# A change to a kernel

A Trainium2 kernel in raw Bass for eight cores. Each change is traced through the code before it is run; then its result is given, and at the end why.

## The inputs

From the reference program:

~~~python
D_MODEL = 1024
BATCH = 8
SEQ = 2048
DEPTH = 2
DEC_BATCH = 128
DEC_SEQ = 4
PAST_LEN = 16384
PAGE_SIZE = 128
EXPAND = 2
D_MIX = EXPAND * D_MODEL
D_A = D_MIX // 2
D_B = D_MIX - D_A
N_HEADS_A = 8
HEAD_DIM_A = D_A // N_HEADS_A
N_HEADS_B = 8
CONV_A_W = 31
CONV_B_W = 3
D_IN = 3 * D_A + 4 * D_B
RMS_EPS = 1e-6
LN_EPS = 1e-5
kernel_name = "hybrid_conformer_shortconv_decode_step"
def setup_inputs(seed: int = 0) -> dict:
    key = jax.random.key(seed)
    ks = jax.random.split(key, 14)
    f32 = jnp.float32
    x_prompt = jax.random.normal(ks[0], (BATCH, SEQ, D_MODEL), f32)
    x_sample = jax.random.normal(ks[1], (DEC_BATCH, DEC_SEQ, D_MODEL), f32)
    state_conv_a = 0.5 * jax.random.normal(ks[2], (DEPTH, DEC_BATCH, CONV_A_W - 1, D_A), f32)
    state_conv_b = 0.5 * jax.random.normal(ks[3], (DEPTH, DEC_BATCH, CONV_B_W - 1, D_B), f32)
    norm_g = 1.0 + 0.02 * jax.random.normal(ks[4], (DEPTH, D_MODEL), f32)
    w_in = jax.random.normal(ks[5], (DEPTH, D_MODEL, D_IN), f32) * D_MODEL ** -0.5
    conv_a_w = jax.random.normal(ks[6], (DEPTH, CONV_A_W, D_A), f32) * CONV_A_W ** -0.5
    conv_a_b = 0.01 * jax.random.normal(ks[7], (DEPTH, D_A), f32)
    ln_a_g = 1.0 + 0.02 * jax.random.normal(ks[8], (DEPTH, D_A), f32)
    ln_a_b = 0.01 * jax.random.normal(ks[9], (DEPTH, D_A), f32)
    conv_b_w = jax.random.normal(ks[10], (DEPTH, CONV_B_W, D_B), f32) * CONV_B_W ** -0.5
    w_out = jax.random.normal(ks[11], (DEPTH, D_MIX, D_MODEL), f32) * D_MIX ** -0.5
    final_g = 1.0 + 0.02 * jax.random.normal(ks[12], (D_MODEL,), f32)
    return {"x_prompt": x_prompt, "x_sample": x_sample,
            "state_conv_a": state_conv_a, "state_conv_b": state_conv_b,
            "norm_g": norm_g, "w_in": w_in, "conv_a_w": conv_a_w, "conv_a_b": conv_a_b,
            "ln_a_g": ln_a_g, "ln_a_b": ln_a_b, "conv_b_w": conv_b_w, "w_out": w_out,
            "final_g": final_g}
~~~

## The kernel

This version passes the check below. Parts that the changes do not touch are left out, as marked.

~~~python
from contextlib import ExitStack
import numpy as np
import concourse.bass as bass
import concourse.mybir as mybir
from concourse.bass_utils import run_bass_kernel_spmd
F32 = mybir.dt.float32
BF16 = mybir.dt.bfloat16
AF = mybir.ActivationFunctionType
ALU = mybir.AluOpType
N_CORES = 8
D = 1024
DEPTH = 2
SEQ = 2048
NS = 16
DS = 4
NSD = NS * DS
T = SEQ + NSD
KC = 8
WA = 31
WB = 3
RMS_EPS = 1e-6
LN_EPS = 1e-5
BLOCKS = [(0, 424), (424, 424), (848, 424), (1272, 424), (1696, 416)]
NB = len(BLOCKS)
BW = 424
NPL = SEQ - BLOCKS[-1][0]
NW = 10
HP = 16
HQ = NPL // 2
QN = SEQ // 2
UQ = HP + QN
UHN = (WA - 1) * NS
USW = NS * (WA - 1 + DS)
NM = 4
NT = 8
RW = BW + 4 * (NM - 1)
NR = 2
NSQ = 4
VHN = (WB - 1) * NS
VSW = NS * (WB - 1 + DS)
K_SAME = 12
RELAX_INPLACE = False
class Res:
    __slots__ = ("name", "w", "r")
    def __init__(self, name):
        self.name = name
        self.w = None
        self.r = []
class Op:
    __slots__ = ("eng", "fn", "deps", "idx", "sig", "cnt", "chan", "name")
class Prog:
    ENGS = ("pe", "act", "dve", "pool", "sp")
    def __init__(self):
        self.ops = {e: [] for e in self.ENGS}
        self.chan_ops = {}
    def op(self, eng, fn, reads=(), writes=(), chan=None, name="", relaxed=()):
        if not RELAX_INPLACE:
            relaxed = ()
        o = Op()
        o.eng, o.fn, o.chan, o.name = eng, fn, chan, name
        o.sig = False
        o.cnt = 0
        o.idx = len(self.ops[eng])
        deps = set()
        for r in reads:
            if r.w is not None and not (r in relaxed and r.w.eng == eng and r.w.chan is None):
                deps.add(r.w)
        for w in writes:
            rel = w in relaxed
            if w.w is not None and not (rel and w.w.eng == eng and w.w.chan is None):
                deps.add(w.w)
            for x in w.r:
                if not (rel and x.eng == eng and x.chan is None):
                    deps.add(x)
        deps.discard(o)
        keep = []
        for d in deps:
            if d.chan is None and chan is None and d.eng == eng:
                if eng == "pe":
                    continue
                if o.idx - d.idx > K_SAME:
                    continue
            keep.append(d)
            d.sig = True
        o.deps = keep
        for r in reads:
            r.r.append(o)
        for w in writes:
            w.w = o
            w.r = []
        self.ops[eng].append(o)
        if chan is not None:
            self.chan_ops.setdefault(chan, []).append(o)
        return o
# ... lines 95 to 134 left out
def build_nc():
    nc = bass.Bass("TRN2", target_bir_lowering=False)
    P = Prog()
    es = ExitStack()
    def din(name, shape, dt=F32):
        return nc.dram_tensor(name, list(shape), dt, kind="ExternalInput").ap()
    def dout(name, shape, dt=F32):
        return nc.dram_tensor(name, list(shape), dt, kind="ExternalOutput").ap()
# ... lines 143 to 159 left out
    def sb(name, shape, dt):
        return es.enter_context(nc.sbuf_tensor(name, list(shape), dt))
    x_sb = sb("x_sb", [128, KC, T], F32)
# ... lines 163 to 168 left out
    rep = sb("rep", [128, NR, NT, RW], BF16)
# ... lines 170 to 175 left out
    NTH, NSZ, NRR = 2, 6, 2
    th_t = sb("th_t", [128, NTH, BW], F32)
    sz_t = sb("sz_t", [128, NSZ, BW], F32)
    rstd_t = sb("rstd_t", [128, 3, BW], F32)
    rr_t = rstd_t
# ... lines 181 to 192 left out
    vecs = sb("vecs_sb", [128, 72], F32)
# ... lines 194 to 196 left out
    psum = es.enter_context(nc.psum_tensor("ps", [128, 8, 512], F32))
    R = Res
    x_r = [[R(f"x{k}_{b}") for b in range(NB)] for k in range(KC)]
# ... lines 200 to 203 left out
    rep_r = [R(f"rep{i}") for i in range(NR)]
# ... lines 205 to 213 left out
    th_r = [R(f"th{i}") for i in range(NTH)]
    sz_r = [R(f"sz{i}") for i in range(NSZ)]
    rstd_r = [R("rstd0"), R("rstd1"), R("rstd2")]
    rr_r = rstd_r
# ... lines 218 to 222 left out
    vecs_r, cmat_r, cwa_r, cwb_r = R("vecs"), R("cmat"), R("cwa"), R("cwb")
# ... lines 224 to 226 left out
    bank_r = [R(f"bank{i}") for i in range(8)]
    class Rot:
        def __init__(self, ids):
            self.ids = list(ids)
            self.i = 0
        def next(self):
            v = self.ids[self.i % len(self.ids)]
            self.i += 1
            return v
# ... lines 236 to 240 left out
    def chan(name):
        chans.append(name)
        return name
# ... lines 244 to 251 left out
    ch_copy = chan("copy")
    def bank(i, n):
        return psum[:, i, 0:n]
    for b, (c0, n) in enumerate(BLOCKS):
# ... lines 256 to 264 left out
    def w_out_of(l, kk0):
        wseq.extend(w_out_r[l, kk0 + kk] for kk in range(4))
# ... lines 267 to 275 left out
    wstate = {"loaded": 0, "next": 0, "dead": 0}
    def w_load(n, gate=()):
        for _ in range(n):
            i = wstate["loaded"]
            if i >= len(wseq) or i >= wstate["dead"] + NW:
                return
            s = i % NW
            P.op("pool", (lambda e, i=i, s=s: e.dma_start(out=wsl[:, s, :], in_=wseq[i])),
                 reads=list(gate), writes=[w_r[s]], chan=ch_w[s], name=f"wload{i}")
            wstate["loaded"] += 1
    def w_get(k):
        start = wstate["next"]
        wstate["next"] += k
        w_load(start + k - wstate["loaded"])
        assert wstate["loaded"] >= start + k
        return [(start + i) % NW for i in range(k)]
    def w_free(n):
        wstate["dead"] += n
    def mm_group(bk, n, pairs, reads):
        def fn(e):
            ins = None
            for i, (l_, r_) in enumerate(pairs):
                ins = e.matmul(bank(bk, n), lhsT=l_, rhs=r_, start=(i == 0), stop=(i == len(pairs) - 1))
            return ins
        P.op("pe", fn, reads=reads, writes=[bank_r[bk]])
    def proj(slot, b, bk, by_k=False):
        c0, n = BLOCKS[b]
        if by_k:
            for k in range(KC):
                P.op("pe", (lambda e, k=k: e.matmul(bank(bk, n), lhsT=wsl[:, slot, k * 128:(k + 1) * 128], rhs=h_sb[:, k, c0:c0 + n],
                                                    start=(k == 0), stop=(k == KC - 1))),
                     reads=[w_r[slot], h_r[k][b]], writes=[bank_r[bk]])
            return
        mm_group(bk, n, [(wsl[:, slot, k * 128:(k + 1) * 128], h_sb[:, k, c0:c0 + n]) for k in range(KC)],
                 reads=[w_r[slot]] + [h_r[k][b] for k in range(KC)])
    def rms_sq(b, bk):
        c0, n = BLOCKS[b]
        for kp in range(4):
            s = rot_sq.next()
            P.op("act", (lambda e, s=s, kp=kp: e.activation(
                out=sq[:, s, :, 0:n], in_=x_sb[:, 2 * kp:2 * kp + 2, c0:c0 + n], func=AF.Square)),
                reads=[x_r[2 * kp][b], x_r[2 * kp + 1][b]], writes=[sq_r[s]])
            def fn(e, s=s, kp=kp):
                ins = None
                for i in range(2):
                    ins = e.matmul(bank(bk, n), lhsT=ones_s[:], rhs=sq[:, s, i, 0:n],
                                   start=(kp == 0 and i == 0), stop=(kp == 3 and i == 1))
                return ins
            P.op("pe", fn, reads=[sq_r[s], ones_r], writes=[bank_r[bk]])
    def rms_stats(b, bk):
        c0, n = BLOCKS[b]
        rms_sq(b, bk)
        rs = rot_rr.next()
        P.op("act", (lambda e: e.activation(out=rr_t[:, rs, 0:n], in_=bank(bk, n), func=AF.Ln, bias=RMS_EPS)),
             reads=[bank_r[bk]], writes=[rr_r[rs]])
        P.op("act", (lambda e: e.activation(out=rr_t[:, rs, 0:n], in_=rr_t[:, rs, 0:n], func=AF.Exp, scale=-0.5)),
             reads=[rr_r[rs]], writes=[rr_r[rs]])
        return rs
    def rms_apply(gcol0, b, rs, ks=range(KC)):
        c0, n = BLOCKS[b]
        for k in ks:
            P.op("dve", (lambda e, k=k: e.scalar_tensor_tensor(
                out=h_sb[:, k, c0:c0 + n], in0=x_sb[:, k, c0:c0 + n], scalar=vecs[:, gcol0 + k:gcol0 + k + 1],
                in1=rr_t[:, rs, 0:n], op0=ALU.mult, op1=ALU.mult)),
                reads=[x_r[k][b], rr_r[rs], vecs_r], writes=[h_r[k][b]])
    def final_apply(b, rs, ks=range(KC)):
        c0, n = BLOCKS[b]
        for k in ks:
            P.op("dve", (lambda e, k=k: e.scalar_tensor_tensor(
                out=x_sb[:, k, c0:c0 + n], in0=x_sb[:, k, c0:c0 + n], scalar=vecs[:, 64 + k:65 + k],
                in1=rr_t[:, rs, 0:n], op0=ALU.mult, op1=ALU.mult)),
                reads=[x_r[k][b], rr_r[rs], vecs_r], writes=[x_r[k][b]])
            if k % 2:
                P.op("sp", (lambda e, k=k: e.dma_start(out=y_fm[:, k - 1:k + 1, c0:c0 + n], in_=x_sb[:, k - 1:k + 1, c0:c0 + n])),
                     reads=[x_r[k - 1][b], x_r[k][b]], chan=ch_out[k // 2])
    def out_block(b, slots, next_bank, hook=None):
        c0, n = BLOCKS[b]
        for m in range(KC):
            bk = next_bank()
            pairs = [(wsl[:, slots[kk], m * 128:(m + 1) * 128], y_sb[:, kk, c0:c0 + n]) for kk in range(4)]
            mm_group(bk, n, pairs, reads=[w_r[s] for s in slots] + [y_r[kk][b] for kk in range(4)])
            P.op("dve", (lambda e, bk=bk, m=m: e.tensor_tensor(
                out=x_sb[:, m, c0:c0 + n], in0=x_sb[:, m, c0:c0 + n], in1=bank(bk, n), op=ALU.add)),
                reads=[bank_r[bk], x_r[m][b]], writes=[x_r[m][b]])
            if hook is not None:
                hook(m)
    def a_head_prep(l, j):
        s = j % 2
        P.op("dve", (lambda e: e.tensor_tensor(
            out=wc[:, s, :, :].rearrange("r a (c p) -> r a c p", p=2),
            in0=cmat[:, 128:160].rearrange("r (c p) -> r c p", p=2).unsqueeze(1).broadcast_to([128, NM * NT, 16, 2]),
            in1=cw_a[:, j, :].rearrange("r (a p) -> r a p", p=2).unsqueeze(2).broadcast_to([128, NM * NT, 16, 2]), op=ALU.mult)),
            reads=[cmat_r, cwa_r], writes=[wc_r[s]])
    def a_hist_load(l, j):
        P.op("sp", (lambda e: e.dma_start(out=hista[:, j % 2, :], in_=hist_a_d[:, l, j])), writes=[hista_r[j % 2]], chan=ch_hista[j % 2])
    def a_hist(l, j):
        P.op("dve", (lambda e: e.tensor_scalar_mul(out=usam[:, 0:UHN], in0=hista[:, j % 2, 0:UHN], scalar1=2.0)),
             reads=[hista_r[j % 2]], writes=[uh_r])
    def a_samp(j, hf):
        t0 = 32 * hf
        def win(e):
            u = usam[:, t0:t0 + 32]
            return bass.AP(u.tensor, u.offset, [list(u.ap[0]), [NS, WA], [1, 32]])
        P.op("pool", (lambda e: e.tensor_tensor(
            out=prod[:, :, :], in0=win(e), in1=hista[:, j % 2, UHN:UHN + WA].unsqueeze(2).broadcast_to([128, WA, 32]), op=ALU.mult)),
            reads=[us_r, uh_r, hista_r[j % 2]], writes=sq_r[0:3])
        n = WA
        while n > 2:
            h = (n + 1) // 2
            P.op("pool", (lambda e, n=n, h=h: e.tensor_tensor(
                out=prod[:, 0:n - h, :], in0=prod[:, 0:n - h, :], in1=prod[:, h:n, :], op=ALU.add)), reads=sq_r[0:3], writes=sq_r[0:3])
            n = h
        P.op("pool", (lambda e: e.tensor_tensor(out=cbs[:, t0:t0 + 32], in0=prod[:, 0, :], in1=prod[:, 1, :], op=ALU.add)),
             reads=sq_r[0:3], writes=[cbs_r])
    def st_conv(gp, banks):
        ms, rp, n = gp["j"] % 2, gp["rep"], gp["n"]
        gp["bd"] = banks
        for h in range(2):
            def fn(e, h=h):
                ins = None
                for m in range(NM):
                    for q in range(4):
                        t = 4 * h + q
                        off = 4 * (NM - 1 - m)
                        ins = e.matmul(psum[32 * q:32 * q + 32, banks[h], 0:n], lhsT=wc[:, ms, NM * t + m, :], rhs=rep[:, rp, t, off:off + n],
                                       start=(m == 0), stop=(m == NM - 1), tile_position=(0, 32 * q), skip_group_check=True)
                return ins
            P.op("pe", fn, reads=[wc_r[ms], rep_r[rp]], writes=[bank_r[banks[h]]])
        for h in range(2):
            P.op("dve", (lambda e, h=h: e.tensor_copy(cb[:, h, 0:n], bank(banks[h], n))), reads=[bank_r[banks[h]]], writes=[cb_r[h]])
        for i, s in enumerate(gp["sts"]):
            s["bd"] = banks[i]
    def st_mean(gp, i):
        s, n = gp["sts"][i], gp["n"]
        bd, single = s["bd"], len(gp["sts"]) == 1
        nb = BLOCKS[s["b"]][1]
        def fn(e):
            ins = None
            for p in ((0, 1) if single else (i,)):
                c = n * p if single else 0
                for h in range(2):
                    ins = e.matmul(psum[:, bd, c:c + n], lhsT=um[:, 2 * h + p, :], rhs=cb[:, h, 0:n],
                                   start=(h == 0 and c == 0), stop=(h == 1), skip_group_check=True)
            if single:
                ins = e.matmul(psum[:, bd, NPL:nb], lhsT=cmat16[:], rhs=cbs[:], start=False, stop=True, skip_group_check=True)
            return ins
        P.op("pe", fn, reads=cb_r + [um_r] + ([cbs_r, cm16_r] if single else []), writes=[bank_r[bd]])
        s["d2"] = i2 = rot_d2.next()
        cbc = cbias[:, s["l"] * 8 + s["j"]:s["l"] * 8 + s["j"] + 1]
        P.op("act", (lambda e: e.activation(out=d2[:, i2, 0:nb], in_=bank(bd, nb), func=AF.Square, bias=cbc)),
             reads=[bank_r[bd], cbias_r], writes=[d2_r[i2]])
    def st_var_mm(s, bk):
        nb = BLOCKS[s["b"]][1]
        mm_group(bk, nb, [(ones_v[:], d2[:, s["d2"], 0:nb])], reads=[d2_r[s["d2"]], ones_r])
        s["vb"] = bk
    def st_rstd(pair, single):
        ops = []
        if pair:
            vb, n = pair[0]["vb"], BLOCKS[pair[0]["b"]][1]
            for t, s in enumerate(pair):
                s["rstd"], s["rstd_r"] = rstd_t[:, t, 0:n], rstd_r[t]
                ops.append((rstd_t[:, t, 0:n], bank(vb + t, n), [bank_r[vb + t]], [rstd_r[t]]))
        for s in single:
            nb = BLOCKS[s["b"]][1]
            s["rstd"], s["rstd_r"] = rstd_t[:, 2, 0:nb], rstd_r[2]
            ops.append((rstd_t[:, 2, 0:nb], bank(s["vb"], nb), [bank_r[s["vb"]]], [rstd_r[2]]))
        for o, i, rd, wr in ops:
            P.op("act", (lambda e, o=o, i=i: e.activation(out=o, in_=i, func=AF.Ln, bias=LN_EPS)), reads=rd, writes=wr)
            P.op("act", (lambda e, o=o: e.activation(out=o, in_=o, func=AF.Exp, scale=-0.5)), reads=wr, writes=wr)
    def st_tt(s):
        n, bd = BLOCKS[s["b"]][1], s["bd"]
        s["tt"] = it = rot_tt.next()
        cbc = cbias[:, s["l"] * 8 + s["j"]:s["l"] * 8 + s["j"] + 1]
        P.op("dve", (lambda e: e.scalar_tensor_tensor(out=tt_t[:, it, 0:n], in0=bank(bd, n), scalar=cbc, in1=s["rstd"],
                                                      op0=ALU.add, op1=ALU.mult)),
             reads=[bank_r[bd], s["rstd_r"], cbias_r], writes=[tt_r[it]])
    def st_silu(s):
        n, it, o = BLOCKS[s["b"]][1], s["tt"], s["l"] * 8 + s["j"]
        gcol, bcol = vecs[:, 32 + o:33 + o], vecs[:, 48 + o:49 + o]
        P.op("act", (lambda e: e.activation(out=tt_t[:, it, 0:n], in_=tt_t[:, it, 0:n], func=AF.Silu, scale=gcol, bias=bcol)),
             reads=[tt_r[it], vecs_r], writes=[tt_r[it]])
    def st_y(s):
        b, it, isz = s["b"], s["tt"], s["sz"]
        c0, n = BLOCKS[b]
        jj = s["j"] % 4
        P.op("dve", (lambda e: e.tensor_tensor(out=y_sb[:, jj, c0:c0 + n], in0=tt_t[:, it, 0:n], in1=sz_t[:, isz, 0:n], op=ALU.mult)),
             reads=[tt_r[it], sz_r[isz]], writes=[y_r[jj][b]])
    q_conv, q_y, hold = [], [], []
    cur = {}
    def pipe(at, b):
        single = [cur["s"]] if "s" in cur else []
        tail = b == 3 and single and not q_conv and "g" not in cur
        if at == 0:
            if tail:
                st_var_mm(single[0], 7)
                st_rstd([], single)
        elif at == 1:
            if b == 3 and single and not tail:
                st_var_mm(single[0], 7)
            if b in (1, 4) and "g" in cur:
                pair = cur["g"]["sts"]
                for i, s in enumerate(pair):
                    st_var_mm(s, (6 if b == 1 else 2) + i)
                st_rstd(pair, [])
                if b == 4 and single:
                    st_rstd([], single)
            if q_conv and q_conv[0]["at"] == b:
                cur["g"] = q_conv.pop(0)
                st_conv(cur["g"], (6, 7) if b == 2 else (4, 5))
            if b % 2 == 0:
                while q_y:
                    st_y(q_y.pop(0))
            if b == 0 and single:
                st_tt(single[0])
                st_silu(single[0])
        elif at == 2:
            if b in (0, 2, 3) and "g" in cur:
                st_mean(cur["g"], 0)
                if b == 2:
                    cur["s"] = cur.pop("g")["sts"][0]
            if b in (1, 4) and "g" in cur:
                for s in cur["g"]["sts"]:
                    st_tt(s)
            if tail:
                st_tt(single[0])
        else:
            if b in (0, 3) and "g" in cur:
                st_mean(cur["g"], 1)
            if b == 0 and single:
                st_y(cur.pop("s"))
            if b in (1, 4) and "g" in cur:
                for s in cur.pop("g")["sts"]:
                    st_silu(s)
                    q_y.append(s)
            if tail:
                st_silu(single[0])
                q_y.append(cur.pop("s"))
    def a_copy(st):
        b = st["b"]
        last = b == NB - 1
# ... lines 516 to 518 left out
        if b % 2 == 0:
            hold.append({"l": st["l"], "j": st["j"], "sts": [], "n": n, "rep": rot_rep.next(), "at": (3, 0, 2)[b // 2]})
        gp = hold[0]
        gp["sts"].append(st)
        rp = gp["rep"]
        for i in ((0, 1) if last else (b % 2,)):
            for sh in range(4):
                off = HP - 15 + q0 + sh
                P.op("sp", (lambda e, i=i, sh=sh, off=off: e.dma_start(
                    out=rep[64 * i + 16 * sh:64 * i + 16 * sh + 16, rp, :, 0:rn], in_=ubuf[:, i, off:off + rn])),
                    reads=[u_r[b], (u_r[2 * (b // 2) - 2 + i] if b > 1 else pad_r)],
                    writes=[rep_r[rp]] if b % 2 == 0 and i == 0 and sh == 0 else [], chan=ch_rep[rp])
        rep_r[rp].w = P.ops["sp"][-1]
        if last or b % 2:
            q_conv.append(hold.pop())
    def a_th(st):
        n = BLOCKS[st["b"]][1]
        bg = st["banks"][0]
        st["th"] = ith = rot_th.next()
        P.op("act", (lambda e: e.activation(out=th_t[:, ith, 0:n], in_=bank(bg, n), func=AF.Tanh, scale=0.5)),
             reads=[bank_r[bg]], writes=[th_r[ith]])
    def a_u(st):
        j, b, ith, bv = st["j"], st["b"], st["th"], st["banks"][1]
        n = BLOCKS[b][1]
        q0 = HP + BW * (b // 2)
        last = b == NB - 1
        npr = NPL if last else n
        def glu(out, c, d, writes):
            i0, i1 = th_t[:, ith, c:d], psum[:, bv, c:d]
            if len(out.shape) == 3:
                i0, i1 = [v.rearrange("r (p q) -> r p q", p=2) for v in (i0, i1)]
            P.op("dve", (lambda e: e.scalar_tensor_tensor(out=out, in0=i0, scalar=1.0, in1=i1, op0=ALU.add, op1=ALU.mult)),
                 reads=[bank_r[bv], th_r[ith]], writes=writes)
        glu(ubuf[:, :, q0:q0 + HQ] if last else ubuf[:, b % 2, q0:q0 + n], 0, npr, [u_r[b]])
        if last:
            hw = (WA - 1) // 2
            glu(usam[:, UHN:USW], npr, n, [us_r])
            glu(oa_t[:, j, 0:hw], HQ - hw, HQ, [oa_r[j]])
            glu(oa_t[:, j, hw:], npr - hw, n, [oa_r[j]])
        a_copy(st)
    def a_sz(st):
        n = BLOCKS[st["b"]][1]
        bz = st["banks"][2]
        st["sz"] = isz = st["b"] if st["b"] < NB - 1 else NB - 1 + st["j"] % 2
        P.op("act", (lambda e: e.activation(out=sz_t[:, isz, 0:n], in_=bank(bz, n), func=AF.Silu)),
             reads=[bank_r[bz]], writes=[sz_r[isz]])
    def a_state(l, j, b, slots):
        g = j * NB + b
        return {"l": l, "j": j, "b": b, "g": g, "slots": slots,
                "banks": ((2, 3, 1), (0, 2, 3), (1, 0, 2), (3, 1, 2), (0, 1, 0))[b]}
    def a_step(st, pipe, by_k=False):
        b, g = st["b"], st["g"]
        sg, sv, szw = st["slots"]
        bg, bv, bz = st["banks"]
        pipe(0, b)
        proj(sg, b, bg, by_k)
        a_th(st)
        pipe(1, b)
        proj(sv, b, bv)
        a_u(st)
        pipe(2, b)
        proj(szw, b, bz)
        a_sz(st)
        pipe(3, b)
        if b == NB - 1:
            w_free(2)
            w_load(0 if g == NB - 1 and not st["l"] else 1, gate=[th_r[st["th"]]])
            a_samp(st["j"], 0)
            a_samp(st["j"], 1)
            if st["j"] + 1 < 8:
                a_hist_load(st["l"], st["j"] + 1)
            w_free(1)
        else:
            if b == 2:
                w_load((0, 2, 3, 3, 2, 3, 3, 3)[st["j"]], gate=[u_r[2]])
            elif b == 3:
                w_load(1, gate=[th_r[st["th"]]])
    def a_finish(l):
        P.op("dve", (lambda e: e.tensor_scalar_mul(out=oa_t[:], in0=oa_t[:], scalar1=0.5)), reads=oa_r, writes=oa_r)
        P.op("sp", (lambda e: e.dma_start(out=oa_p[:, l], in_=oa_t[:, :, 0:WA - 1])), reads=oa_r, chan=ch_oa)
        P.op("sp", (lambda e: e.dma_start(out=oa_new[:, l], in_=oa_t[:, :, WA - 1:])), reads=oa_r, chan=ch_oa)
    def b_hist(l, j):
        P.op("dve", (lambda e: e.tensor_copy(vsam[:, 0:VHN], histb[:, l, j, :])),
             reads=[histb_r], writes=[vh_r])
    b_pend = []
    def b_flush():
        while b_pend:
            b_taps(b_pend.pop(0))()
    def b_taps(st):
        l, j, b, isz = st
        jj, n = j % 4, BLOCKS[b][1]
        c0 = BLOCKS[b][0]
        last = b == NB - 1
        q0 = HP + BW * (b // 2)
# ... lines 613 to 620 left out
        else:
# ... lines 622 to 624 left out
            seq = [(ac[:, 0:n], vbuf[:, p, q0 - 1:q0 - 1 + n], 0), (ac[:, 0:n], vbuf[:, 1 - p, o1:o1 + n], 1),
                   (ac[:, 0:n], vbuf[:, p, q0:q0 + n], 2)]
        for i, (o, v, k) in enumerate(seq):
            wcol = cw_b[:, l, j, k:k + 1]
            creads = [vs_r, vh_r] if i >= 4 else rd
            if k == 0:
                P.op("dve", (lambda e, o=o, v=v, wcol=wcol: e.tensor_scalar_mul(out=o, in0=v, scalar1=wcol)),
                     reads=creads + [cwb_r], writes=[acr])
            else:
                P.op("dve", (lambda e, o=o, v=v, wcol=wcol: e.scalar_tensor_tensor(
                    out=o, in0=v, scalar=wcol, in1=o, op0=ALU.mult, op1=ALU.add)),
                    reads=creads + [cwb_r, acr], writes=[acr])
        return lambda: P.op("dve", (lambda e: e.tensor_tensor(out=y_sb[:, jj, c0:c0 + n], in0=ac[:, 0:n], in1=sz_t[:, isz, 0:n], op=ALU.mult)),
                            reads=[acr, sz_r[isz]], writes=[y_r[jj][b]])
    def b_step(l, j, b, slots, g=None, mid=None):
        n = BLOCKS[b][1]
        last = b == NB - 1
        npr = NPL if last else n
        s_zb, s_gb, s_gc, s_hb = slots
        if g is None:
            bzb, bgb = [pool_all.next() for _ in range(2)]
        else:
            bzb, bgb, bgc, bhb = (0, 1, 0, 1) if g % 2 else (2, 3, 2, 3)
            pipe(0, b)
        proj(s_zb, b, bzb)
        if b == 2:
            b_hist(l, j)
        if g is not None:
            pipe(1, b)
        isz = b if b < NB - 1 else NB - 1 + j % 2
        P.op("act", (lambda e: e.activation(out=sz_t[:, isz, 0:n], in_=bank(bzb, n), func=AF.Silu)),
             reads=[bank_r[bzb]], writes=[sz_r[isz]])
        proj(s_gb, b, bgb)
        P.op("dve", (lambda e: e.tensor_tensor(out=sz_t[:, isz, 0:n], in0=bank(bgb, n), in1=sz_t[:, isz, 0:n], op=ALU.mult)),
             reads=[bank_r[bgb], sz_r[isz]], writes=[sz_r[isz]])
        if g is not None:
            pipe(2, b)
        if b_pend and b_pend[0][2] % 2:
            b_flush()
        if mid is not None:
            mid()
        if g is None:
            bgc, bhb = [pool_all.next() for _ in range(2)]
        proj(s_gc, b, bgc)
        igc = rot_th.next()
        P.op("act", (lambda e: e.activation(out=th_t[:, igc, 0:n], in_=bank(bgc, n), func=AF.Copy)),
             reads=[bank_r[bgc]], writes=[th_r[igc]])
        proj(s_hb, b, bhb)
        if g is not None:
            pipe(3, b)
        q0 = HP + BW * (b // 2)
        def gate(out, c, d, writes):
            i0, i1 = psum[:, bhb, c:d], th_t[:, igc, c:d]
            if len(out.shape) == 3:
                i0, i1 = [v.rearrange("r (p q) -> r p q", p=2) for v in (i0, i1)]
            P.op("dve", (lambda e: e.tensor_tensor(out=out, in0=i0, in1=i1, op=ALU.mult)),
                 reads=[bank_r[bhb], th_r[igc]], writes=writes)
        gate(vbuf[:, :, q0:q0 + HQ] if last else vbuf[:, b % 2, q0:q0 + n], 0, npr, [v_r[b]])
        if last:
            gate(vsam[:, VHN:], npr, n, [vs_r])
            gate(ob_t[:, j, 0:1], HQ - 1, HQ, [ob_r[j]])
            gate(ob_t[:, j, 1:], npr - 1, n, [ob_r[j]])
        if g is None:
            b_flush()
        b_pend.append((l, j, b, isz))
        if last and g is None:
            b_flush()
    def b_finish(l):
        P.op("sp", (lambda e: e.dma_start(out=ob_p[:, l], in_=ob_t[:, :, 0:WB - 1])), reads=ob_r, chan=ch_ob)
        P.op("sp", (lambda e: e.dma_start(out=ob_new[:, l], in_=ob_t[:, :, WB - 1:])), reads=ob_r, chan=ch_ob)
    rs_of = {}
    w_load(1)
    w_load(2, gate=[x_r[7][0]])
    P.op("pool", (lambda e: e.dma_start(out=um[:], in_=um_d)), reads=[x_r[7][NB - 1]], writes=[um_r], chan=ch_c[5])
    w_load(2)
    def first_head():
        slots = w_get(3)
        sts = [a_state(0, 0, b, slots) for b in range(NB)]
# ... lines 703 to 705 left out
        def stats(b):
            rs_of[b] = rms_stats(b, 6 + b % 2)
        def gproj(b):
            proj(sg, b, sts[b]["banks"][0], True)
        def vz(b):
            proj(sv, b, sts[b]["banks"][1])
            proj(szw, b, sts[b]["banks"][2])
        def evac(b):
            a_th(sts[b])
            a_u(sts[b])
            a_sz(sts[b])
        stats(0)
        P.op("act", lambda e: e.dma_start(out=cw_a[:], in_=cw_a_d[:, 0]), writes=[cwa_r], chan=ch_c[2])
        P.op("act", lambda e: e.dma_start(out=cw_b[:], in_=cw_b_d), writes=[cwb_r], chan=ch_c[3])
        P.op("pe", (lambda e: e.matmul(psum[:, 7, 0:16], lhsT=cmat[:, 0:128], rhs=vecs[:, 16:32], start=True, stop=True)),
             reads=[cmat_r, vecs_r], writes=[bank_r[7]])
        P.op("act", (lambda e: e.activation(out=cbias[:], in_=psum[:, 7, 0:16], func=AF.Copy)),
             reads=[bank_r[7]], writes=[cbias_r])
        rms_apply(0, 0, rs_of[0])
        gproj(0)
        stats(1)
        rms_apply(0, 1, rs_of[1])
        vz(0)
        stats(2)
        rms_apply(0, 2, rs_of[2])
        gproj(1)
        vz(1)
        evac(0)
        evac(1)
        P.op("dve", (lambda e: e.tensor_scalar_mul(out=cmat16[:], in0=cmat[:, 0:128], scalar1=0.5)), reads=[cmat_r], writes=[cm16_r])
        a_head_prep(0, 0)
        stats(3)
        rms_apply(0, 3, rs_of[3])
        gproj(2)
        vz(2)
        stats(4)
        evac(2)
        rms_apply(0, 4, rs_of[4], range(4))
        gproj(3)
        vz(3)
        a_hist_load(0, 0)
        evac(3)
        rms_apply(0, 4, rs_of[4], range(4, 8))
        w_load(1, gate=[u_r[3]])
        a_hist(0, 0)
        def pipe4(at, b):
            if at == 0:
                first.append(q_conv.pop(0))
                st_conv(first[0], (6, 7))
            elif at in (1, 2):
                st_mean(first[0], at - 1)
            else:
                for i, s in enumerate(first[0]["sts"]):
                    st_var_mm(s, 4 + i)
                st_rstd(first[0]["sts"], [])
                a_head_prep(0, 1)
        a_step(sts[NB - 1], pipe4, by_k=True)
    first = []
    def pipe5(at, b):
        pipe(at, b)
        for s in first[0]["sts"]:
            if at == 0:
                st_tt(s)
            elif at == 1:
                st_silu(s)
            elif at == 2:
                st_y(s)
    b0_rot = ((0, 1, 6, 7, 2, 3), (2, 3, 4, 5, 6, 7, 0, 1), (0, 1, 4, 5, 2, 3), (2, 3, 4, 5, 0, 1), (0, 1, 4, 5, 6, 7, 2, 3))
    out_rot = ((0, 2, 3, 1), (1, 0, 2, 3), (3, 1, 0, 2), (0, 3, 2, 1), (2, 3, 1, 0))
    for l in range(DEPTH):
        for j in range(8):
            if l == 0 and j == 0:
                first_head()
                continue
            slots = w_get(7 if j == 4 else 3)
            for b in range(NB):
                st = a_state(l, j, b, slots[0:3])
                def pipe6(at, b):
                    pipe(at, b)
                    if b in (1, 2) and at == 3:
                        rms_apply(l * 8, NB - 1, rs_of[NB - 1], range(4 * b - 4, 4 * b))
                a_step(st, pipe5 if (l, st["g"]) == (0, NB) else pipe6 if j == 0 else pipe, by_k=j == 0)
                if j == 0 and b == 0:
                    rs_of[NB - 1] = rms_stats(NB - 1, 6)
                if j == 4 and b >= 1:
                    out_block(b - 1, slots[3:7], Rot(out_rot[b]).next)
                if j == 5 and b == 0:
                    out_block(NB - 1, out_slots, Rot(out_rot[b]).next)
                    w_free(4)
                if b == 0 and j == 0:
                    a_hist_load(l, j)
                if b == 3:
                    a_hist(l, j)
                    if j + 1 < 8:
                        a_head_prep(l, j + 1)
            if j == 4:
                out_slots = slots[3:7]
        rs_of.clear()
        if l == 0:
            P.op("act", lambda e: e.dma_start(out=histb[:], in_=hist_b_d), writes=[histb_r], chan=ch_c[4])
        for j in range(8):
            outs = j in (0, 3, 7)
# ... lines 808 to 810 left out
            if l == 0 and j in (1, 4):
                if j == 1:
                    P.op("act", lambda e: e.dma_start(out=cw_a[:], in_=cw_a_d[:, 1]), writes=[cwa_r], chan=ch_c[6])
                P.op("act", (lambda e, l2=j // 4: e.dma_start(out=oa_copy[l2], in_=sa_orig[l2, :, DS:WA - 1, :])), chan=ch_copy)
            def norm(b, rs, ks):
                if l + 1 < DEPTH:
                    rms_apply((l + 1) * 8, b, rs, ks)
                else:
                    final_apply(b, rs, ks)
            def out_norm(b):
                if j == 7 and 1 <= b < NB - 1:
                    rs_of[b - 1] = rms_stats(b - 1, pool_all.next())
                def hook(m):
                    if j == 7 and b >= 1:
                        if b == NB - 1 and m == 2:
                            rs_of[b - 1] = rms_stats(b - 1, pool_all.next())
                        if m >= 4:
                            norm(b - 1, rs_of[b - 1], [2 * m - 8, 2 * m - 7])
                out_block(b, slots[4:8], pool_all.next, hook)
            for b in range(NB):
                if j == 0:
                    g = 8 * NB + b
                    b_step(l, j, b, slots[0:4], g)
                    if b == NB - 1:
                        w_free(4)
                    w_load(4)
                    out_block(b, slots[4:8], Rot(b0_rot[b]).next)
                    if b == 1:
                        a_finish(l)
                    if b % 2:
                        b_taps(b_pend.pop(0))()
                    elif b == NB - 1:
                        b_flush()
                else:
                    b_step(l, j, b, slots[0:4], mid=(lambda: out_norm(b - 2)) if outs and b >= 2 else None)
                    if b == NB - 1:
                        w_free(4)
                    w_load(4)
            if outs and j:
                out_norm(NB - 2)
                out_norm(NB - 1)
            if outs:
                w_free(4)
        b_finish(l)
    rs_of[NB - 1] = rms_stats(NB - 1, pool_all.next())
    final_apply(NB - 1, rs_of[NB - 1])
    final_waits = ch_out + [ch_oa, ch_ob, ch_copy]
    sem_ctx = {}
    for e in Prog.ENGS:
        sem_ctx[e] = es.enter_context(nc.semaphore(f"s_{e}"))
    chan_sems = {c: es.enter_context(nc.semaphore(f"c_{c}")) for c in chans}
    block = es.enter_context(nc.Block())
    P.emit(nc, block, sem_ctx, chan_sems, final_waits)
    es.close()
    return nc
_NC_CACHE = {}
def _get_nc():
    if "nc" not in _NC_CACHE:
        _NC_CACHE["nc"] = build_nc()
    return _NC_CACHE["nc"]
def _prep_shared(norm_g, w_in, conv_a_w, conv_a_b, ln_a_g, ln_a_b, conv_b_w, w_out, final_g):
    f = np.float32
    w_in_r = np.ascontiguousarray(
        np.asarray(w_in, f).reshape(DEPTH, KC, 128, 56, 128).transpose(0, 3, 2, 1, 4)).reshape(DEPTH, 56, 128, 1024)
    w_out_r = np.ascontiguousarray(np.asarray(w_out, f).reshape(DEPTH, 16, 128, 1024))
    wa = np.asarray(conv_a_w, f).reshape(DEPTH, WA, 8, 16, NT)
# ... lines 877 to 892 left out
    def pv(v):
        return np.asarray(v, f).reshape(-1, 8, 128).transpose(2, 0, 1).reshape(128, -1)
    vecs = np.ascontiguousarray(np.concatenate(
        [pv(norm_g), pv(conv_a_b), pv(ln_a_g), pv(ln_a_b), pv(np.asarray(final_g, f)[None])], axis=1))
    cmat = np.zeros((128, 160), f)
    cmat[:, 0:128] = np.eye(128, dtype=f) - f(1.0 / 128)
    cmat[:, 128:160] = 0.5 * np.tile(np.repeat(np.eye(16, dtype=f), 2, axis=1), (8, 1))
    return dict(w_in_r=w_in_r, w_out_r=w_out_r, cw_a=cw_a, cw_b=cw_b, vecs=vecs, cmat=cmat, um=um)
def _token_order():
    order = []
    for b in range(0, NB, 2):
        c0 = BLOCKS[b][0]
        c1 = c0 + 2 * BW if b + 1 < NB else SEQ
        order += list(range(c0, c1, 2)) + list(range(c0 + 1, c1, 2))
    return np.asarray(order + list(range(SEQ, T)))
# ... lines 908 to 956 left out
~~~

## The check

Each version is built for the chip and then run in the instruction-level simulator with its race detector on. The run must end, and the outputs must be finite and agree with the reference within bounds. A version can fail by a data race, a semaphore race, a deadlock, NaN or inf, wrong values, a read of memory that it has not written, or a refusal by the build. The simulator fills memory that was never written with NaN and refuses most reads of bytes that still belong to an earlier tile. The race detector takes semaphore waits and drains, with what follows from them, as order. Queue order serves between TensorE's matmuls and transposes, except in the row-tile case below; on another engine it does not order a compute instruction's write after an earlier compute instruction's read, whatever the distance. It also counts as data races, when nothing orders them, two engines on one PSUM bank and 32-partition quadrant, reads included; two matmuls from different row tiles of one tiling mode into one bank and quadrant; and two Pool instructions in which different Q7 cores both read or both write the same 16 partitions, the cores being counted from each operand's start partition. A wait on an engine's compute instruction covers its earlier compute instructions. Most reads of SBUF or PSUM bytes last written under another tensor's name are refused, padding included.

## Change 1, to the kernel above

~~~diff
--- before.py
+++ after.py
@@ -338,13 +338,21 @@
                 out=h_sb[:, k, c0:c0 + n], in0=x_sb[:, k, c0:c0 + n], scalar=vecs[:, gcol0 + k:gcol0 + k + 1],
                 in1=rr_t[:, rs, 0:n], op0=ALU.mult, op1=ALU.mult)),
                 reads=[x_r[k][b], rr_r[rs], vecs_r], writes=[h_r[k][b]])
-    def final_apply(b, rs, ks=range(KC)):
+    def final_apply(b, rs, ks=range(KC), eng="dve"):
         c0, n = BLOCKS[b]
         for k in ks:
-            P.op("dve", (lambda e, k=k: e.scalar_tensor_tensor(
-                out=x_sb[:, k, c0:c0 + n], in0=x_sb[:, k, c0:c0 + n], scalar=vecs[:, 64 + k:65 + k],
-                in1=rr_t[:, rs, 0:n], op0=ALU.mult, op1=ALU.mult)),
-                reads=[x_r[k][b], rr_r[rs], vecs_r], writes=[x_r[k][b]])
+            if eng == "pool":
+                P.op("act", (lambda e, k=k: e.activation(
+                    out=x_sb[:, k, c0:c0 + n], in_=x_sb[:, k, c0:c0 + n], func=AF.Copy, scale=vecs[:, 64 + k:65 + k])),
+                    reads=[x_r[k][b], vecs_r], writes=[x_r[k][b]])
+                P.op("pool", (lambda e, k=k: e.tensor_tensor(
+                    out=x_sb[:, k, c0:c0 + n], in0=x_sb[:, k, c0:c0 + n], in1=rr_t[:, rs, 0:n], op=ALU.mult)),
+                    reads=[x_r[k][b], rr_r[rs]], writes=[x_r[k][b]])
+            else:
+                P.op("dve", (lambda e, k=k: e.scalar_tensor_tensor(
+                    out=x_sb[:, k, c0:c0 + n], in0=x_sb[:, k, c0:c0 + n], scalar=vecs[:, 64 + k:65 + k],
+                    in1=rr_t[:, rs, 0:n], op0=ALU.mult, op1=ALU.mult)),
+                    reads=[x_r[k][b], rr_r[rs], vecs_r], writes=[x_r[k][b]])
             if k % 2:
                 P.op("sp", (lambda e, k=k: e.dma_start(out=y_fm[:, k - 1:k + 1, c0:c0 + n], in_=x_sb[:, k - 1:k + 1, c0:c0 + n])),
                      reads=[x_r[k - 1][b], x_r[k][b]], chan=ch_out[k // 2])
@@ -401,10 +409,12 @@
                                        start=(m == 0), stop=(m == NM - 1), tile_position=(0, 32 * q), skip_group_check=True)
                 return ins
             P.op("pe", fn, reads=[wc_r[ms], rep_r[rp]], writes=[bank_r[banks[h]]])
+        for i, s in enumerate(gp["sts"]):
+            s["bd"] = banks[i]
+    def st_cast(gp):
+        banks, n = gp["bd"], gp["n"]
         for h in range(2):
             P.op("dve", (lambda e, h=h: e.tensor_copy(cb[:, h, 0:n], bank(banks[h], n))), reads=[bank_r[banks[h]]], writes=[cb_r[h]])
-        for i, s in enumerate(gp["sts"]):
-            s["bd"] = banks[i]
     def st_mean(gp, i):
         s, n = gp["sts"][i], gp["n"]
         bd, single = s["bd"], len(gp["sts"]) == 1
@@ -431,10 +441,10 @@
     def st_rstd(pair, single):
         ops = []
         if pair:
-            vb, n = pair[0]["vb"], BLOCKS[pair[0]["b"]][1]
+            n = BLOCKS[pair[0]["b"]][1]
             for t, s in enumerate(pair):
                 s["rstd"], s["rstd_r"] = rstd_t[:, t, 0:n], rstd_r[t]
-                ops.append((rstd_t[:, t, 0:n], bank(vb + t, n), [bank_r[vb + t]], [rstd_r[t]]))
+                ops.append((rstd_t[:, t, 0:n], bank(s["vb"], n), [bank_r[s["vb"]]], [rstd_r[t]]))
         for s in single:
             nb = BLOCKS[s["b"]][1]
             s["rstd"], s["rstd_r"] = rstd_t[:, 2, 0:nb], rstd_r[2]
@@ -462,45 +472,50 @@
              reads=[tt_r[it], sz_r[isz]], writes=[y_r[jj][b]])
     q_conv, q_y, hold = [], [], []
     cur = {}
-    def pipe(at, b):
+    def pipe(at, b, alone=True, hook=None):
         single = [cur["s"]] if "s" in cur else []
         tail = b == 3 and single and not q_conv and "g" not in cur
         if at == 0:
             if tail:
                 st_var_mm(single[0], 7)
                 st_rstd([], single)
+            if b in (1, 4) and "g" in cur:
+                st_mean(cur["g"], 1)
         elif at == 1:
             if b == 3 and single and not tail:
                 st_var_mm(single[0], 7)
             if b in (1, 4) and "g" in cur:
                 pair = cur["g"]["sts"]
                 for i, s in enumerate(pair):
-                    st_var_mm(s, (6 if b == 1 else 2) + i)
+                    st_var_mm(s, ((1, 7) if b == 1 and alone else (6, 7) if b == 1 else (2, 3))[i])
                 st_rstd(pair, [])
                 if b == 4 and single:
                     st_rstd([], single)
+            if b % 2 == 0:
+                while q_y:
+                    st_y(q_y.pop(0))
+            if hook is not None:
+                hook()
+            if b == 0 and single:
+                st_tt(single[0])
+                st_silu(single[0])
+        elif at == 1.5:
             if q_conv and q_conv[0]["at"] == b:
                 cur["g"] = q_conv.pop(0)
                 st_conv(cur["g"], (6, 7) if b == 2 else (4, 5))
-            if b % 2 == 0:
-                while q_y:
-                    st_y(q_y.pop(0))
-            if b == 0 and single:
-                st_tt(single[0])
-                st_silu(single[0])
         elif at == 2:
-            if b in (0, 2, 3) and "g" in cur:
-                st_mean(cur["g"], 0)
-                if b == 2:
-                    cur["s"] = cur.pop("g")["sts"][0]
             if b in (1, 4) and "g" in cur:
                 for s in cur["g"]["sts"]:
                     st_tt(s)
             if tail:
                 st_tt(single[0])
+            if b in (0, 2, 3) and "g" in cur:
+                st_cast(cur["g"])
         else:
-            if b in (0, 3) and "g" in cur:
-                st_mean(cur["g"], 1)
+            if b in (0, 2, 3) and "g" in cur:
+                st_mean(cur["g"], 0)
+                if b == 2:
+                    cur["s"] = cur.pop("g")["sts"][0]
             if b == 0 and single:
                 st_y(cur.pop("s"))
             if b in (1, 4) and "g" in cur:
@@ -548,7 +563,8 @@
             if len(out.shape) == 3:
                 i0, i1 = [v.rearrange("r (p q) -> r p q", p=2) for v in (i0, i1)]
             P.op("dve", (lambda e: e.scalar_tensor_tensor(out=out, in0=i0, scalar=1.0, in1=i1, op0=ALU.add, op1=ALU.mult)),
-                 reads=[bank_r[bv], th_r[ith]], writes=writes)
+                 reads=[bank_r[bv], th_r[ith]] + passed, writes=writes)
+        passed = [rep_r[cur["g"]["rep"]]] if b in (0, 2) and "g" in cur else []
         glu(ubuf[:, :, q0:q0 + HQ] if last else ubuf[:, b % 2, q0:q0 + n], 0, npr, [u_r[b]])
         if last:
             hw = (WA - 1) // 2
@@ -575,24 +591,22 @@
         a_th(st)
         pipe(1, b)
         proj(sv, b, bv)
+        pipe(1.5, b)
         a_u(st)
         pipe(2, b)
         proj(szw, b, bz)
         a_sz(st)
         pipe(3, b)
         if b == NB - 1:
-            w_free(2)
-            w_load(0 if g == NB - 1 and not st["l"] else 1, gate=[th_r[st["th"]]])
+            w_free(3)
             a_samp(st["j"], 0)
+            w_load(2)
             a_samp(st["j"], 1)
             if st["j"] + 1 < 8:
                 a_hist_load(st["l"], st["j"] + 1)
-            w_free(1)
         else:
             if b == 2:
                 w_load((0, 2, 3, 3, 2, 3, 3, 3)[st["j"]], gate=[u_r[2]])
-            elif b == 3:
-                w_load(1, gate=[th_r[st["th"]]])
     def a_finish(l):
         P.op("dve", (lambda e: e.tensor_scalar_mul(out=oa_t[:], in0=oa_t[:], scalar1=0.5)), reads=oa_r, writes=oa_r)
         P.op("sp", (lambda e: e.dma_start(out=oa_p[:, l], in_=oa_t[:, :, 0:WA - 1])), reads=oa_r, chan=ch_oa)
@@ -644,20 +658,24 @@
         if g is None:
             bzb, bgb = [pool_all.next() for _ in range(2)]
         else:
-            bzb, bgb, bgc, bhb = (0, 1, 0, 1) if g % 2 else (2, 3, 2, 3)
-            pipe(0, b)
+            bzb, bgb, bgc, bhb = ((2, 3, 0, 1), (0, 1, 2, 3), (0, 1, 2, 3), (2, 3, 0, 1), (0, 1, 2, 3))[b]
+            pipe(0, b, False)
         proj(s_zb, b, bzb)
         if b == 2:
             b_hist(l, j)
+        isz = b if b < NB - 1 else NB - 1 + j % 2
+        def silu_z():
+            P.op("act", (lambda e: e.activation(out=sz_t[:, isz, 0:n], in_=bank(bzb, n), func=AF.Silu)),
+                 reads=[bank_r[bzb]], writes=[sz_r[isz]])
         if g is not None:
-            pipe(1, b)
-        isz = b if b < NB - 1 else NB - 1 + j % 2
-        P.op("act", (lambda e: e.activation(out=sz_t[:, isz, 0:n], in_=bank(bzb, n), func=AF.Silu)),
-             reads=[bank_r[bzb]], writes=[sz_r[isz]])
+            pipe(1, b, False, silu_z)
+        else:
+            silu_z()
         proj(s_gb, b, bgb)
         P.op("dve", (lambda e: e.tensor_tensor(out=sz_t[:, isz, 0:n], in0=bank(bgb, n), in1=sz_t[:, isz, 0:n], op=ALU.mult)),
              reads=[bank_r[bgb], sz_r[isz]], writes=[sz_r[isz]])
         if g is not None:
+            pipe(1.5, b)
             pipe(2, b)
         if b_pend and b_pend[0][2] % 2:
             b_flush()
@@ -745,16 +763,17 @@
         vz(3)
         a_hist_load(0, 0)
         evac(3)
-        rms_apply(0, 4, rs_of[4], range(4, 8))
         w_load(1, gate=[u_r[3]])
-        a_hist(0, 0)
         def pipe4(at, b):
             if at == 0:
                 first.append(q_conv.pop(0))
                 st_conv(first[0], (6, 7))
+                st_cast(first[0])
+                rms_apply(0, 4, rs_of[4], range(4, 8))
+                a_hist(0, 0)
             elif at in (1, 2):
                 st_mean(first[0], at - 1)
-            else:
+            elif at == 3:
                 for i, s in enumerate(first[0]["sts"]):
                     st_var_mm(s, 4 + i)
                 st_rstd(first[0]["sts"], [])
@@ -770,7 +789,7 @@
                 st_silu(s)
             elif at == 2:
                 st_y(s)
-    b0_rot = ((0, 1, 6, 7, 2, 3), (2, 3, 4, 5, 6, 7, 0, 1), (0, 1, 4, 5, 2, 3), (2, 3, 4, 5, 0, 1), (0, 1, 4, 5, 6, 7, 2, 3))
+    b0_rot = ((2, 3, 6, 7, 0, 1), (0, 1, 4, 5, 6, 7, 2, 3), (0, 1, 4, 5, 2, 3), (2, 3, 4, 5, 0, 1), (0, 1, 4, 5, 6, 7, 2, 3))
     out_rot = ((0, 2, 3, 1), (1, 0, 2, 3), (3, 1, 0, 2), (0, 3, 2, 1), (2, 3, 1, 0))
     for l in range(DEPTH):
         for j in range(8):
@@ -820,11 +839,19 @@
             def out_norm(b):
                 if j == 7 and 1 <= b < NB - 1:
                     rs_of[b - 1] = rms_stats(b - 1, pool_all.next())
+                late = l + 1 == DEPTH and b >= NB - 2
+                if j == 7 and late and b == NB - 2:
+                    final_apply(b - 1, rs_of[b - 1], range(4), "pool")
                 def hook(m):
                     if j == 7 and b >= 1:
                         if b == NB - 1 and m == 2:
                             rs_of[b - 1] = rms_stats(b - 1, pool_all.next())
-                        if m >= 4:
+                            if late:
+                                final_apply(b - 1, rs_of[b - 1], range(4), "pool")
+                        if late:
+                            if m == KC - 1:
+                                final_apply(b - 1, rs_of[b - 1], range(4, KC))
+                        elif m >= 4:
                             norm(b - 1, rs_of[b - 1], [2 * m - 8, 2 * m - 7])
                 out_block(b, slots[4:8], pool_all.next, hook)
             for b in range(NB):
@@ -846,12 +873,13 @@
                     if b == NB - 1:
                         w_free(4)
                     w_load(4)
+            if j == 7:
+                b_finish(l)
             if outs and j:
                 out_norm(NB - 2)
                 out_norm(NB - 1)
             if outs:
                 w_free(4)
-        b_finish(l)
     rs_of[NB - 1] = rms_stats(NB - 1, pool_all.next())
     final_apply(NB - 1, rs_of[NB - 1])
     final_waits = ch_out + [ch_oa, ch_ob, ch_copy]
~~~

### Trace

1. Hunks in diff order.
 - `final_apply` gains `eng`; "pool" runs an ACT `Copy` with a per-partition scale, then a Pool multiply on `x_sb`.
 - `st_conv` loses its DVE casts, which become `st_cast` (`cb`, two banks).
 - `st_rstd` takes each item's own `vb`.
 - `pipe` gains `alone`, `hook` and stage 1.5. Conv moves to 1.5, cast to 2, mean 0 to 3, mean 1 to stage 0 of the next block; var banks at b=1 become (1,7) or (6,7).
 - `a_u` adds `passed`, a read of `rep_r`.
 - `a_step` calls 1.5; `w_free`/`w_load` are regrouped and the b=3 load is gone.
 - `b_step` gets new banks and `silu_z` as hook.
 - `first_head` moves four `rms_apply` ops and `a_hist` into `pipe4`.
 - `b0_rot` changes. `out_norm` gets a late path. `b_finish` moves earlier.

2. Late path, l=1, j=7. `out_norm(3)` runs `rms_stats(2)`, then `final_apply(2, ..., range(4), "pool")`; its hook at m=7 does k=4..7 on DVE. `out_norm(4)` runs `rms_stats(3)` at m=2, Pool for k=0..3, and DVE for 4..7 at m=7. Then block 4 follows the loop. Each k of blocks 2 and 3 is scaled once, and each odd k stores its pair. `late` is also true in j=3, but both uses test `j == 7`.

3. Is the new pair of ops legal and ordered? All Pool operands are fp32 SBUF starting at partition 0, so each Q7 core stays on its own 16 partitions. The Trainium skill's ScalarE page lets an ACTIVATE take its scale as a per-partition pointer. ACT writes `x_r`, and Pool reads and writes the same `x_r`, so Pool waits on ACT and the store waits on Pool. On ACT, the earlier `Square` of x0,x1 lies six ops before the first `Copy`, under K_SAME, and `Ln` has also waited on the matmul that consumed the squares. DVE's k=4..7 waits on `rr_r`. The next `Ln` into a reused `rr` slot finds the Pool and DVE readers in its list.

4. Pipeline life of a pair from b=3: conv (4,5) at 1.5, cast at 2, mean 0 into bank 4 at 3; at b=4 mean 1 into bank 5 at 0, var into 2,3 at 1, tt at 2, silu and pop at 3; y at b=0 stage 1. The b=0 pair does the same across b=0,1 with y at b=2. The single convolves at b=2 into (6,7), means at 3, becomes `cur["s"]`, takes its var into 7 at b=3. Does any cast overwrite a live `cb`? Casts fall at b=0, 2, 3; the means that use them end at b=1 stage 0, b=2 stage 3, b=4 stage 0. None overlaps.

5. Banks. b=1 var in bank 1: `a_state` gives b=1 banks (0,2,3), and bank 1 held z of b=0, already read by `a_sz`; b=2 first rewrites it after the `Ln`. Bank 7: the single's var was read at b=4. b=4 var in 2,3: b=4's banks are (0,1,0). Reads of one bank by two engines are not tracked against each other, so Square on ACT and `st_tt` on DVE need an order: tt waits on rstd, which follows the var matmul, which follows Square.

6. B step, j=0. At b=0 the banks are 2,3,0,1 and the live ones 4,5,6; the single's tt at stage 1 ends bank 6, then `out_block(0)` uses 2,3,6,7,0,1, leaving 4,5 alone. At b=1 var uses (6,7) since `alone` is False, and mean 1 goes to 5. After b=1 the rotation may take 4..7, since tt has passed. At b=2 the single sits in 6, and `b0_rot[2]` and `[3]` avoid 6 and 7. Tail at b=3: var to 7 at stage 0, tt at 2, silu at 3, y at b=4.

7. Does `silu_z` overwrite an `sz` before `st_y`? The hook follows the `q_y` loop. The pair (0,1) is emptied at b=0 before sz[0] is written, the pair (2,3) at b=2 before sz[2]; the single of head 7 uses index 5 against 4 here. Ordered by the position of `hook()`.

8. `rep` slots go 0,1,0 | 1,0,1. At b=0 of head 1 conv reads rep1 and `a_copy` writes rep 1 next; 1.5 precedes `a_u`, so conv is in the reader list first. b=2 behaves alike with rep 0.

9. With the casts moved behind `a_u`, could the `ubuf` write wait on a partial DMA count? u_r[0] was read by only some of the eight copies on the channel. `passed` adds `rep_r`, whose writer is the last copy, so the deps contain the full count; at b=2 it is the single's channel likewise. b=1 and b=3 follow those waits in DVE order. The glu also becomes a reader of that rep, so the next copies wait for it. How `emit` (left out) folds several counts of one channel is unseen.

10. Weight counts (loaded/dead). Five loads, one more in `first_head`: 6; after head 0: 8/3. Head 1: 10, then 12/6. Head 2: 15, then 17/9. Head 3: 19 (limit 19), then 21/12. Head 4 takes 7, start 12, needs 19: held. It ends 24/15; b=0 of head 5 frees 4, dead 19. Heads 5, 6, 7 end 29/22, 34/25, 37/28. B j=0 needs 36 of 37. Layer 0 totals 28+44=72, leaving 78/72; layer 1 head 0 gives 80/75, and head 4 needs 91 of 93. The assert holds, and no slot is reused before its readers are registered.

11. `first_head`: `pipe4` at 0 does conv, cast, `rms_apply` 4..7 and `a_hist` before `proj(sg)`, so `h_sb` is whole when read. rr slot of `stats(4)` is untouched until then. At 1.5 `pipe4` does nothing, since its last branch is `at == 3`; otherwise st_rstd would have run twice. `pipe5` forwards 1.5 to `pipe`. `a_hist_load(0, 0)` precedes `a_hist`, and `a_samp` reads usam afterwards.

12. Same-engine distances above 12 get no wait. The single's `st_y` reads `tt` at b=0 stage 3; the next pair's tt in B j=0 comes after gate, 8 adds, and the sz multiply, at distances 11 and 12, still kept. The adds also wait on matmuls that waited on earlier adds when banks 2 and 3 come round. On Pool, the two loads between the `a_samp` calls leave the `prod` dependency three ops apart.

13. `b_finish` after j=7's block loop: all `ob_t` gates are issued by b=4, and `ob_r` carries them; layer 1's gates then wait for both stores.

14. Weighing: every moved read still has its writer earlier in program order and is listed in a resource, so waits point backwards and no cycle forms. The riskiest access is the `ubuf` write now ahead of the cast; `reads=[bank_r[bv], th_r[ith]] + passed` closes it on the printed lines. Second is the ACT/Pool chain on `x_sb`, closed by `x_r[k][b]`. The forecast is a pass, with the residual doubt in the unseen `emit`.

Verdict before the run: it passes the check (chance of passing: 82 in 100).

### Result

The version passed the check. It also gave the right result on a Trainium2 chip.

## Why change 1 passed

A near version failed with a semaphore race:

~~~text
SemaphoreRace: DVE (I-12257) waits for semaphore $145 c_rep1 >= 1600, which can be met by SP (I-14936) (incremented it to 1552), SP (I-14937) (incremented it to 1568), SP (I-14938) (incremented it to 1584), SP (I-14939) (incremented it to 1600) and also by SP (I-14941) (incremented it to 1616), SP (I-14942) (incremented it to 1632), SP (I-14943) (incremented it to 1648), SP (I-14944) (incremented it to 1664): on hardware the wait may pass after either.
~~~

From that version to this one (the hunks that bear on the fault; 2 others are left out):

~~~diff
--- before.py
+++ after.py
@@ -498,4 +500,8 @@
                 st_tt(single[0])
                 st_silu(single[0])
+        elif at == 1.5:
+            if q_conv and q_conv[0]["at"] == b:
+                cur["g"] = q_conv.pop(0)
+                st_conv(cur["g"], (6, 7) if b == 2 else (4, 5))
         elif at == 2:
             if b in (1, 4) and "g" in cur:
@@ -504,7 +510,6 @@
             if tail:
                 st_tt(single[0])
-            if q_conv and q_conv[0]["at"] == b:
-                cur["g"] = q_conv.pop(0)
-                st_conv(cur["g"], (6, 7) if b == 2 else (4, 5))
+            if b in (0, 2, 3) and "g" in cur:
+                st_cast(cur["g"])
         else:
             if b in (0, 2, 3) and "g" in cur:
@@ -559,5 +564,6 @@
                 i0, i1 = [v.rearrange("r (p q) -> r p q", p=2) for v in (i0, i1)]
             P.op("dve", (lambda e: e.scalar_tensor_tensor(out=out, in0=i0, scalar=1.0, in1=i1, op0=ALU.add, op1=ALU.mult)),
-                 reads=[bank_r[bv], th_r[ith]], writes=writes)
+                 reads=[bank_r[bv], th_r[ith]] + passed, writes=writes)
+        passed = [rep_r[cur["g"]["rep"]]] if b in (0, 2) and "g" in cur else []
         glu(ubuf[:, :, q0:q0 + HQ] if last else ubuf[:, b % 2, q0:q0 + n], 0, npr, [u_r[b]])
         if last:
@@ -586,4 +592,5 @@
         pipe(1, b)
         proj(sv, b, bv)
+        pipe(1.5, b)
         a_u(st)
         pipe(2, b)
@@ -669,4 +676,5 @@
              reads=[bank_r[bgb], sz_r[isz]], writes=[sz_r[isz]])
         if g is not None:
+            pipe(1.5, b)
             pipe(2, b)
         if b_pend and b_pend[0][2] % 2:
~~~

The place most easily broken is the DVE write of `ubuf` in `glu`, which overwrites bytes that earlier `rep` copies on SP read. A copy of block b reads `u_r[b]` and, for b above 1, one block of the pair before it, so the last readers of a given `u_r` need not be the last copy on the channel. A dependency on them alone asks for a partial count of `ch_rep[rp]`.

The near version shows this. DVE waits for `c_rep1 >= 1600`, yet SP's next four copies carry the same semaphore on to 1664 with nothing ordering them after that wait or after the increments it counts. The rule comes from the message: "on hardware the wait may pass after either". The Trainium skill's DMA page agrees: with two DMAs in flight on one semaphore, a later one's early engine completions can fill the count.

This version issues `st_conv` at stage 1.5, before `a_u`, and makes the write read `rep_r[cur["g"]["rep"]]`. Its writer is the group's last copy, through `rep_r[rp].w = P.ops["sp"][-1]`, so the wait names the full count. In the near version's diff the convolution was issued at stage 2, after `a_u`, and `passed` did not exist. How `emit` merges two counts of one channel is not printed; that it keeps the larger is likely.

The trace in hindsight. The forecast was right. Step 9 decided it: it asked whether the `ubuf` write could wait on a partial count, and closed it with `passed`.

Step 12's distances are right: between that `st_y` and the pair's two `st_tt` at b=1 stage 2 lie the DVE `gate`, eight `out_block` adds and the `sz` multiply, which gives 11 and 12, and `K_SAME` keeps both. Whether they share a `tt` slot, so that there is a dependency to keep, depends on `rot_tt`, which is left out.

Step 5 does not hold for heads 4 and 5. In head 4 `out_block(0)` rewrites bank 1 before b=2 does, since `out_rot[1]` starts with 1, and in head 5 `out_block(NB - 1)` uses bank 1 after the z of b=0. Both are still ordered through `bank_r[1]`.

Steps 8 and 9 relied on left-out lines for the `rep` rotation and `emit`. The pass settles step 9's doubt about several counts on one channel, for this program.

To carry over. When a change moves engine work past a write that must wait for DMAs sharing one channel semaphore, check that the write waits for the last copy issued on that channel so far, not for an intermediate count that later copies can fill, unless those later copies are ordered after the wait or after the increments it counts.
